# A change to a kernel

A Trainium2 kernel in raw Bass. Each change is traced through the code before it is run; then its result is given, and at the end why.

## The inputs

From the reference program:

~~~python
D_MODEL = 2048
BATCH = 1
SEQ = 256
DEPTH = 1
POOL_WINDOWS = (2, 4, 8, 16)
POOL_GROUPS = 4
POOL_GROUP_DIM = D_MODEL // 16
POOL_WIDTH = POOL_GROUPS * POOL_GROUP_DIM
GDN_HEAD_DIM = 128
GDN_HEADS = (3 * D_MODEL // 8) // GDN_HEAD_DIM
GDN_WIDTH = GDN_HEADS * GDN_HEAD_DIM
GDN_CONV = 4
GDN_CHUNK = 64
LRU_BLOCK_DIM = 128
LRU_WIDTH = D_MODEL - POOL_WIDTH - GDN_WIDTH
LRU_BLOCKS = LRU_WIDTH // LRU_BLOCK_DIM
LRU_CONV = 4
LRU_C = 8.0
IN_SIZES = (POOL_WIDTH, GDN_WIDTH, GDN_WIDTH, GDN_WIDTH, GDN_WIDTH, GDN_HEADS, GDN_HEADS, LRU_WIDTH, LRU_WIDTH)
IN_COLS = POOL_WIDTH + 4 * GDN_WIDTH + 2 * GDN_HEADS + 2 * LRU_WIDTH
D_FF = 3 * D_MODEL
FFN_CONV = 3
EPS = 1e-6
DEPTH_2 = 2
CHUNK = 64
Q_BLOCK = 128
N_BRANCH = 3
BRANCH_WIDTH = D_MODEL // 2
A_NOPE = 128
A_ROPE = 64
A_V = 128
A_HEADS = BRANCH_WIDTH // A_V
A_Q_RANK = D_MODEL // 4
A_KV_RANK = D_MODEL // 8
A_ROPE_THETA = 10000.0
B_DK = 64
B_DV = 128
B_HEADS = BRANCH_WIDTH // B_DV
B_ROT = B_DK // 4
def setup_inputs(seed=0):
    out = dict(first_inputs(seed))
    for name, value in second_inputs(seed + 1).items():
        if name != "x":
            out[name + "_2"] = value
    return out
def setup_inputs(seed=0):
    import zlib
    import numpy as np
    out = dict(_drawn_inputs(seed))
    spreads = {}
    factors = {'norm1_w': 3.225,
     'pool_b': 8.0,
     'gdn_norm_w': 5.776,
     'lru_conv_b': 2.809,
     'lru_ba': 8.0,
     'lru_bx': 8.0,
     'norm2_w': 3.378,
     'g_pre_2': 4.1,
     'a_g_cq_2': 8.0,
     'a_g_ckv_2': 8.0,
     'a_g_q_2': 8.0,
     'a_g_k_2': 8.0,
     'b_g_q_2': 8.0,
     'b_g_k_2': 8.0,
     'b_g_sub_2': 8.0,
     'c_g_q_2': 8.0,
     'c_g_k_2': 8.0,
     'c_rel_bias_2': 4.687}
    for name, (base, spread) in spreads.items():
        noise = np.random.default_rng([zlib.crc32(name.encode()), seed]).standard_normal(out[name].shape)
        drawn = base * np.exp(spread * noise) if base else spread * noise
        out[name] = jnp.asarray(drawn.astype(out[name].dtype))
    for name, factor in factors.items():
        out[name] = (out[name] * factor).astype(out[name].dtype)
    return out
~~~

## The kernel

This version passes the check below. Parts that the changes do not touch are left out, as marked.

~~~python
from contextlib import ExitStack
import concourse.bass as bass
import numpy as np
from concourse import mybir
F32 = mybir.dt.float32
F32R = mybir.dt.float32r
ALU = mybir.AluOpType
ACT = mybir.ActivationFunctionType
LN_EXP = "natural_log_exp_and_others"
GELU_TANH = "gelu_apprx_tanh_and_others"
SIGMOID = "sigmoid_and_others"
P = 128
# ... lines 13 to 30 left out
NH = 8
# ... lines 32 to 62 left out
def first_constants():
# ... lines 64 to 67 left out
    for b in (1, 2, 4, 8, 16, 32):
        pair = t // (2 * b)
        low = ((pair[:, None] == pair[None, :]) & ((t // b)[:, None] % 2 == 1) & ((t // b)[None, :] % 2 == 0))
# ... lines 71 to 82 left out
        S = Semaphores(nc)
# ... lines 84 to 207 left out
def first_block(nc, t, ctx, S, g):
# ... lines 209 to 217 left out
    with ExitStack() as scope:
# ... lines 219 to 278 left out
        pd, py = sig, pre
# ... lines 280 to 350 left out
        def _(act):
# ... lines 352 to 575 left out
            def ffn_third(third, last):
                n0 = B_FFN + third * FFN_BODIES
                with act.Fori(0, 8) as i:
                    n = n0 + i
                    for s in range(2):
                        pair = third * 16 + 2 * i + s
                        split_hi(act, n, 2 * s + 1)
                        act.wait_ge(S["ff_u"], pair + 1)
                        act.wait_ge(S[f"ff_prod{s}"], third * 8 + i)
                        act.activation(fg[:, s, :], pre[:, s, :], ACT.Copy,
                                       scale=vec("ffn_conv", 3 * pair + 2)).then_inc(S["ftap0"], 1)
                        act.wait_ge(S["fconv"], 2 * pair + 2)
# ... lines 588 to 609 left out
        def _(dve):
# ... lines 611 to 982 left out
            def ffn_third(third, last):
                n0 = B_FFN + third * FFN_BODIES
                with dve.Fori(0, 8) as i:
                    n = n0 + i
                    for s in range(2):
                        pair = third * 16 + 2 * i + s
                        split_lo(dve, n, 2 * s + 1)
                        dve.wait_ge(S["unit_done"], 4 * n + 2 * s + 1)
                        dve.wait_ge(S["fconv"], 2 * pair)
                        scaled(dve, pre[:, s, :], bank[0]).then_inc(S["ff_u"], 1)
                        dve.wait_ge(S["ftap0"], pair + 1)
                        for d in (1, 2):
                            if d > 1:
                                dve.wait_ge(S["fconv"], 2 * pair + d - 1)
                            dve.scalar_tensor_tensor(fg[:, s, d:], pre[:, s, 0:SEQ - d], vec("ffn_conv", 3 * pair + 2 - d),
# ... lines 998 to 1005 left out
                        dve.wait_ge(S["ff_v"], pair + 1)
                        dve.wait_ge(S["ff_gelu"], pair + 1)
# ... lines 1008 to 1027 left out
        def _(pe):
# ... lines 1029 to 1221 left out
            def ffn_third(third, last):
                n0 = B_FFN + third * FFN_BODIES
                with pe.Fori(0, 8) as i:
                    n = n0 + i
                    for s in range(2):
                        pair = third * 16 + 2 * i + s
                        at_least(pe, "ff_u", pair)
# ... lines 1229 to 1231 left out
                        pe.wait_ge(S["ff_v"], pair)
# ... lines 1233 to 1254 left out
L_PRE, L_A, L_B, L_C, L_OUT, L_BODIES = 0, 2, 6, 22, 46, 50
# ... lines 1256 to 1262 left out
BR_A, BR_B, BR_C = 0, 1, 2
# ... lines 1264 to 1284 left out
def hybrid_layers(nc, t, out, ctx, S, g):
# ... lines 1286 to 1293 left out
    with ExitStack() as scope:
# ... lines 1295 to 1440 left out
        def _(pool):
            pool.memset(qk[:, 0:2, :], 0.0).then_inc(S["qk_zero"], 1)
# ... lines 1443 to 1480 left out
        def _(act):
# ... lines 1482 to 1535 left out
            def pair_hooks(l, j, k):
                T, pair = head_no(l, BR_A, 2 * j), l * (NH // 2) + j
# ... lines 1538 to 1576 left out
            def pair_body(l, i, hooks):
                n, pair = base(l) + L_A + i, l * (NH // 2) + i
                T = head_no(l, BR_A, 2 * i)
                for b in range(4):
                    split_hi(act, n + (b + 1) // 4, (b + 1) % 4, {1: UQ, 2: HALF}.get(b, UNIT))
                    hooks(b)
                    if b == 3:
                        act.wait_ge(S["qr_ss"], pair + 1)
                        act.activation(ors, m[1][:, SEQ:2 * SEQ], ACT.Ln, bias=eps[:, 0:1], scale=1.0 / 64).then_inc(S["qr_ln"], 1)
                        act.wait_ge(S["qr_ln"], pair + 1)
# ... lines 1587 to 1696 left out
                    way_out(i, False)
                if l + 1 < NL:
                    factor_act(act, 2 * l + 9, l + 2, rn[:, :])
        @block.vector
        def _(dve):
            def final_factor():
                dve.wait_ge(S["norm_r"], 6)
                dve.scalar_tensor_tensor(rn[:, :], m[0][:, SEQ:2 * SEQ], 1.0 / D, r1, ALU.mult, ALU.mult).then_inc(S["final_ms"], 1)
                dve.wait_ge(S["final_ms"], 1)
                dve.tensor_tensor(rn[:, :], rn[:, :], r1, ALU.mult).then_inc(S["final_ms"], 1)
                dve.wait_ge(S["norm_r"], 8)
                dve.tensor_tensor(rn[:, :], rn[:, :], r1, ALU.mult).then_inc(S["norm_r"], 1)
            def z_one(T, e):
                dve.wait_ge(S["z_e"], T + 1)
                dve.tensor_scalar(sig[:, e, :], sig[:, e, :], 1e18, 1.0, ALU.min, ALU.add).then_inc(S["z_1p"], 1)
            def norm(l, br, T, B, e):
                dve.wait_ge(S["h_rs"], T + 1)
                dve.wait_ge(S["score0"], T)
                gk = vec(l, ("ak_n", "bk", "ck_h")[br])
                gi = (0, 2, 3)[br]
                q_dst, k_dst = (rope[:, 0, :], rope[:, 1, :]) if br == BR_B else (qk[:, 3, :], qk[:, 2, :])
                dve.scalar_tensor_tensor(q_dst, pre[:, e, :], gq[:, gi:gi + 1], rs[:, 0, :], ALU.mult, ALU.mult).then_inc(S["qk_n"], 1)
                dve.scalar_tensor_tensor(k_dst, pre[:, 3 + e, :], gk, rs[:, 1, :], ALU.mult, ALU.mult).then_inc(S["qk_n"], 1)
            def rotate(T, B):
                dve.wait_ge(S["score1"], B)
                dve.wait_ge(S["qk_n"], 2 * T + 2)
                dve.memset(stat[:, 3, 2:3], 0.0)
                dve.stream_shuffle(rs, rope, B_PARTNERS).then_inc(S["b_rot"], 1)
                dve.wait_ge(S["b_rot"], B + 1)
                dve.tensor_tensor(rs, rs, sin_b.unsqueeze(1).broadcast_to([P, 2, SEQ]), ALU.mult).then_inc(S["b_sin"], 1)
                dve.tensor_tensor(rope, rope, cos_b.unsqueeze(1).broadcast_to([P, 2, SEQ]), ALU.mult).then_inc(S["b_cos"], 1)
                dve.wait_ge(S["b_sin"], B + 1)
                dve.wait_ge(S["b_cos"], B + 1)
                for k, r in enumerate((slice(0, 64), slice(64, P))):
                    dve.tensor_tensor(qk[r, k, :], rope[r, 0, :], rs[r, 0, :], ALU.add).then_inc(S["b_rope"], 1)
                dve.tensor_tensor(qk[:, 2, :], rope[:, 1, :], rs[:, 1, :], ALU.add).then_inc(S["b_rope"], 1)
            def maxima(br, T, B):
                dve.wait_ge(S["p_tr"], T)
                for c in range(2 if br == BR_B else 1):
                    cnt = B if c else T
                    dve.wait_ge(S[f"score{c}"], cnt + 1)
                    if br == BR_C:
                        dve.wait_ge(S["bias_ok"], B + 1)
                    msk = bias_t if br == BR_C else mask
                    dve.memset(stat[:, 3, c:c + 1], 0.0)
                    for k, (a, b) in enumerate(((0, P), (P, 3 * P))):
                        ins = dve.tensor_tensor_reduce(sc[:, c, a:b], m[3 + c][:, a:b], msk[:, a:b], 1.0, -3.0e38, ALU.add,
                                                       ALU.max, stat[:, 2, 2 * c + k:2 * c + k + 1])
                        ins.then_inc(S[f"max{c}"], 1)
                    dve.wait_ge(S[f"max{c}"], 2 * cnt + 2)
                    dve.tensor_scalar(stat[:, 0, 2 * c:2 * c + 2], stat[:, 2, 2 * c:2 * c + 2], -1.0, None, ALU.mult).then_inc(S[f"neg_max{c}"], 1)
            def divide(br, T, B):
                dve.wait_ge(S["prob0"], 2 * T + 2)
                if br == BR_B:
                    dve.wait_ge(S["prob1"], 2 * B + 2)
                nstat = 4 if br == BR_B else 2
                dve.reciprocal(stat[:, 2, 0:nstat], stat[:, 1, 0:nstat]).then_inc(S["recip"], 1)
                dve.wait_ge(S["recip"], T + 1)
                if br == BR_B:
                    dve.tensor_scalar(stat[:, 2, 2:4], stat[:, 2, 2:4], lam[:, 4:5], None, ALU.mult).then_inc(S["b_lam"], 1)
                    dve.wait_ge(S["b_lam"], B + 1)
                for k, (a, b) in enumerate(((0, P), (P, 3 * P))):
                    dve.tensor_scalar(sc[:, 0, a:b], sc[:, 0, a:b], stat[:, 2, k:k + 1], None, ALU.mult).then_inc(S["p_norm"], 1)
                if br == BR_B:
                    dve.wait_ge(S["p_norm"], 2 * T + 2)
                    for k, (a, b) in enumerate(((0, P), (P, 3 * P))):
                        dve.scalar_tensor_tensor(sc[:, 0, a:b], sc[:, 1, a:b], stat[:, 2, 2 + k:3 + k], sc[:, 0, a:b],
                                                 ALU.mult, ALU.add).then_inc(S["b_diff"], 1)
            def gate_out(br, T, B, e):
                dve.wait_ge(S["o_mm"], T + 1)
                dve.wait_ge(S["lo_out"], T)
                dve.wait_ge(S["hi_out"], T)
                if br == BR_B:
                    dve.wait_ge(S["b_rs"], B + 1)
                    dve.scalar_tensor_tensor(oy[:, :], m[2][:, 0:SEQ], gq[:, 4:5], ors, ALU.mult, ALU.mult).then_inc(S["b_on"], 1)
                    dve.wait_ge(S["b_on"], B + 1)
                dve.wait_ge(S["z_silu"], T + 1)
                dve.tensor_tensor(oy[:, :], oy[:, :] if br == BR_B else m[2][:, 0:SEQ], zs[:, e, :], ALU.mult).then_inc(S["o_gated"], 1)
            def out_lo(T, slot):
                dve.wait_ge(S["hi_out"], T + 1)
# ... lines 1777 to 1790 stand in the diff
            def pair_hooks(l, j, k):
                T, pair = head_no(l, BR_A, 2 * j), l * (NH // 2) + j
                if k == 0:
                    norm(l, BR_A, T, None, 0)
                    pair_rope(pair)
                elif k == 1:
                    norm(l, BR_A, T + 1, None, 1)
                    maxima(BR_A, T, None)
                    divide(BR_A, T, None)
                elif k == 2:
                    maxima(BR_A, T + 1, None)
                    divide(BR_A, T + 1, None)
                else:
                    gate_out(BR_A, T, None, 0)
            def pair_tail(l, j, k):
                T = head_no(l, BR_A, 2 * j)
                if k == 0:
                    out_lo(T, place(BR_A, 2 * j))
                    gate_out(BR_A, T + 1, None, 1)
                elif k == 1:
                    out_lo(T + 1, place(BR_A, 2 * j + 1))
            def head_hooks(l, br, j, k):
                T, B = head_no(l, br, j), b_no(l, j)
# ... lines 1814 to 1820 stand in the diff
                    maxima(br, T, B)
                else:
                    divide(br, T, B)
            def head_tail(l, br, j, k):
                T, B = head_no(l, br, j), b_no(l, j)
                if k == 2:
                    gate_out(br, T, B, 0)
                elif k == 3:
                    out_lo(T, place(br, j))
            def pair_body(l, i, hooks):
                n, pair = base(l) + L_A + i, l * (NH // 2) + i
                for b in range(4):
                    if b < 3:
                        split_lo(dve, n, b + 1, {1: UQ, 2: HALF}.get(b, UNIT))
                        hooks(b)
                    else:
                        split_lo_part(dve, n + 1, 0, 0)
                        hooks(b)
                        split_lo_part(dve, n + 1, 0, 1)
                    if b in (1, 2):
                        z_one(head_no(l, BR_A, 2 * i + b - 1), b - 1)
                    elif b == 3:
# ... lines 1843 to 1848 stand in the diff
            def head_body(l, br, i, hooks):
                n, T = base(l) + (L_B, L_C)[br - 1] + i, head_no(l, br, i)
                for b in range(4):
                    split_lo(dve, n + (b + 1) // 4, (b + 1) % 4)
                    hooks(b)
                    if b < 2:
                        first_b = br == BR_B and isinstance(i, int) and i == 0 and b == 0
                        dve.wait_ge(S["qk_n"], 2 * T - 2 if first_b else 2 * T)
                    elif b == 2:
                        dve.wait_ge(S["v_tr"], v_no(l, br, i))
                    else:
                        at_least(dve, "z_silu", T)
                    evict(dve, n, b, pre[:, (0, 3, 5, 7)[b], :])
            def comb_body(l, br, i, hooks, split_y=False):
                n = base(l) + L_COMB[br] + i
                for b in range(4):
                    split_lo(dve, n + (b + 1) // 4, (b + 1) % 4, (HALF, UNIT)[b % 2])
                    hooks(b)
                    s = b // 2
                    if b % 2 == 0:
                        dve.wait_ge(S["bank1"], 2 * (n - N_FIRST) + s - 1)
                        evict(dve, n, b, sg[:, s, :])
                        if shares_unit(br, i):
                            dve.wait_ge(S["gate_e"], shared_gate_no(l, br, i, s) + 1)
                            dve.tensor_scalar(sg[:, s, :], sg[:, s, :], 1e18, 1.0, ALU.min, ALU.add).then_inc(S["gate_1p"], 1)
                        continue
                    dve.wait_ge(S["gate_sig"], gate_no(l, br, i, s) + 1)
                    dve.wait_ge(S["unit_done"], 4 * n + b + 1)
                    j = bass.ds(2 * i + s, 1)
                    if br == BR_A:
                        dve.tensor_tensor(y[:, j, :], sg[:, s, :].unsqueeze(1), bank[1][:, 0:SEQ].unsqueeze(1), ALU.mult).then_inc(S["bank1"], 1)
                    else:
                        dve.tensor_tensor(yt[:, s, :], sg[:, s, :], bank[1][:, 0:SEQ], ALU.mult).then_inc(S["bank1"], 1)
                        dve.wait_ge(S["bank1"], 2 * (n - N_FIRST) + s + 1)
                        dve.tensor_tensor(y[:, j, :], y[:, j, :], yt[:, s, :].unsqueeze(1), ALU.add).then_inc(S["y_done"], 1)
                if split_y:
                    dve.wait_ge(S["y_done"], l * 2 * KT + KT + 2 * i + 2)
                    dve.wait_ge(S["y_hi"], 6 * l + i + 1)
                    two = bass.ds(2 * i + 8, 2)
                    dve.tensor_tensor(mid[:, two, SEQ:2 * SEQ], y[:, bass.ds(2 * i, 2), :], mid[:, two, 0:SEQ].bitcast(F32),
                                      ALU.subtract).then_inc(S["y_lo"], 1)
            for l in range(NL):
                n0 = base(l)
                def gains():
                    dve.wait_ge(S["v2_in"], 16)
                    dve.wait_ge(S["lam0_in"], 16)
                    for k, (name, scale) in enumerate((("aq_n", A_SCALE), ("aq_r", A_SCALE), ("bq", B_SCALE), ("cq_h", C_SCALE))):
                        dve.tensor_scalar(gq[:, k:k + 1], vec(l, name), scale, None, ALU.mult).then_inc(S["gq"], 1)
                    dve.tensor_scalar(gq[:, 4:5], vec(l, "bsub"), lam0[:, l, 1:2], None, ALU.mult).then_inc(S["gq"], 1)
                    lv = vec(l, "lam")
                    dve.tensor_tensor(lam[:, 0:2], lv[:, 0:4:2], lv[:, 1:4:2], ALU.mult).then_inc(S["lam_p"], 1)
                def lambdas():
                    dve.wait_ge(S["lam_e"], l + 1)
                    dve.tensor_tensor(lam[:, 4:5], lam[:, 3:4], lam[:, 2:3], ALU.subtract).then_inc(S["lam_d"], 1)
                    dve.wait_ge(S["lam_d"], 2 * l + 1)
                    dve.tensor_tensor(lam[:, 4:5], lam[:, 4:5], lam0[:, l, 0:1], ALU.subtract).then_inc(S["lam_d"], 1)
                    dve.wait_ge(S["lam_d"], 2 * l + 2)
                def latent_normed(part):
                    dve.wait_ge(S["lat_rs"], 3 * l + part + 1)
                    gains_of = (vec(l, "cq"), vec(l, "ckv"), vec(l, "ak_r"))[part]
                    at, n = LATENT[part]
                    for k in range(n):
                        dve.scalar_tensor_tensor(y[:, 8 + at + k, :], y[:, at + k, :], gains_of[:, k:k + 1], lat_rs[:, part, :],
                                                 ALU.mult, ALU.mult).then_inc(S["lat_n"], 1)
                def latent_lo(part):
                    at, n = LATENT[part]
                    two = slice(LAT + at, LAT + at + n)
                    dve.wait_ge(S["lat_hi"], 2 * l + part + 1)
                    dve.wait_ge(S["lat_n"], 7 * l + at + n)
                    dve.tensor_tensor(mid[:, two, SEQ:2 * SEQ], y[:, 8 + at:8 + at + n, :], mid[:, two, 0:SEQ].bitcast(F32),
                                      ALU.subtract).then_inc(S["lat_lo"], 1)
                for b in range(8):
                    n = n0 + b // 4
                    split_lo(dve, n0 + (b + 1) // 4, (b + 1) % 4, {5: HALF, 6: HALF}.get(b, UNIT))
                    if b == 0:
                        if l == 0:
                            final_factor()
                        dve.wait_ge(S["norm_r"], 2 * l + 9)
                    elif b == 1:
                        gains()
# ... lines 1929 to 1981 left out
        def _(pe):
# ... lines 1983 to 2028 left out
            def pair_hooks(l, j, k):
                T, pair = head_no(l, BR_A, 2 * j), l * (NH // 2) + j
                if k == 0:
                    norm(T)
                elif k == 1:
# ... lines 2034 to 2037 left out
                    pe.wait_ge(S["qr_rope"], 2 * pair + 2)
# ... lines 2039 to 2066 left out
            def pair_body(l, i, hooks):
                n, pair = base(l) + L_A + i, l * (NH // 2) + i
                for b in range(4):
                    hooks(b)
                    if b == 3:
                        pe.wait_ge(S["qr_sq"], pair + 1)
# ... lines 2073 to 2251 left out
~~~

## The check

Each version is built for the chip and then run in the instruction-level simulator with its race detector on. The run must end, and the outputs must be finite and agree with the reference within bounds. A version can fail by a data race, a semaphore race, a deadlock, NaN or inf, wrong values, a read of memory that it has not written, or a refusal by the build. The simulator fills memory that was never written with NaN and refuses most reads of bytes that still belong to an earlier tile. The race detector takes semaphore waits and drains, with what follows from them, as order. Queue order serves between TensorE's matmuls and transposes, except in the row-tile case below; on another engine it does not order a compute instruction's write after an earlier compute instruction's read, whatever the distance. It also counts as data races, when nothing orders them, two engines on one PSUM bank and 32-partition quadrant, reads included; two matmuls from different row tiles of one tiling mode into one bank and quadrant; and two Pool instructions in which different Q7 cores both read or both write the same 16 partitions, the cores being counted from each operand's start partition. A wait on an engine's compute instruction covers its earlier compute instructions. Most reads of SBUF or PSUM bytes last written under another tensor's name are refused, padding included.

## Change 1, to the kernel above

~~~diff
--- before.py
+++ after.py
@@ -1777,14 +1777,15 @@
                 dve.wait_ge(S["o_gated"], T + 1)
                 dve.tensor_tensor(mid[:, slot, SEQ:2 * SEQ], oy[:, :].unsqueeze(1), mid[:, slot, 0:SEQ].bitcast(F32),
                                   ALU.subtract).then_inc(S["lo_out"], 1)
-            def pair_rope(pair):
-                dve.wait_ge(S["qk_zero"], 1)
+            def pair_turn(pair):
                 dve.wait_ge(S["qr_n"], pair + 1)
                 dve.memset(stat[:, 3, 2:3], 0.0)
                 dve.stream_shuffle(rope[:, 1, :], rope[:, 0, :], A_PARTNERS).then_inc(S["qr_rot"], 1)
                 dve.wait_ge(S["qr_rot"], pair + 1)
                 dve.tensor_tensor(rope[:, 1, :], rope[:, 1, :], sin_a, ALU.mult).then_inc(S["qr_s"], 1)
                 dve.tensor_tensor(rope[:, 0, :], rope[:, 0, :], cos_a, ALU.mult).then_inc(S["qr_s"], 1)
+            def pair_rope(pair):
+                dve.wait_ge(S["qk_zero"], 1)
                 dve.wait_ge(S["qr_s"], 2 * pair + 2)
                 for k, r in enumerate((slice(0, 64), slice(64, P))):
                     dve.tensor_tensor(qk[r, k, :], rope[r, 0, :], rope[r, 1, :], ALU.add).then_inc(S["qr_rope"], 1)
@@ -1814,7 +1815,6 @@
                 if k == 0:
                     norm(l, br, T, B, 0)
                     z_one(T, 0)
-                elif k == 1:
                     if br == BR_B:
                         rotate(T, B)
                 elif k == 2:
@@ -1843,6 +1843,7 @@
                         dve.wait_ge(S["qr_rs"], pair + 1)
                         dve.wait_ge(S["qr_pre"], pair + 1)
                         dve.scalar_tensor_tensor(rope[:, 0, :], pre[:, 2, :], gq[:, 1:2], ors, ALU.mult, ALU.mult).then_inc(S["qr_n"], 1)
+                        pair_turn(pair)
                     if b < 2:
                         at_least(dve, "z_silu", head_no(l, BR_A, 2 * i))
                         evict(dve, n, b, pre[:, 7 + b, :])
~~~

### Trace

1. The hunks, in order.
 - Hunk 1 splits `pair_rope(pair)`. The new `pair_turn` waits `qr_n`, clears `stat[:, 3, 2:3]`, shuffles `rope[:, 0, :]` into `rope[:, 1, :]` (`qr_rot`), and multiplies by `sin_a` and `cos_a` (`qr_s`). The rest keeps `qk_zero`, `qr_s`, and the adds into `qk[r, k, :]` (`qr_rope`).
 - Hunk 2 drops `elif k == 1:` in `head_hooks`, so `rotate(T, B)` for BR_B runs at k == 0, after `norm` and `z_one`. It touches `rs`, `rope`, `qk[:, 0:3]`, `b_rot`, `b_sin`, `b_cos`, `b_rope`.
 - Hunk 3 calls `pair_turn(pair)` in `pair_body` at b == 3, right after the write of `rope[:, 0, :]`.

2. Hunk 1 and 3, count of `pair_turn` against `pair_rope`. `pair_body` uses `pair = l * (NH // 2) + i`; the hook uses `l * (NH // 2) + j`. Each pair body writes rope for pair i, and `pair_rope(pair)` runs once per pair in a later hook. So `qr_rot` rises once and `qr_s` twice per pair; `qr_s >= 2 * pair + 2` matches.

3. Does the early turn overwrite rope that something still reads? In pair_body i, `hooks(3)` precedes it and is the hook set of pair i-1, whose `pair_rope(i-1)` ran at hooks k == 0. Its adds read `rope[r, 0, :]` and `rope[r, 1, :]` on the same engine, incrementing `qr_rope`. Queue order does not order a later write after an earlier read here. The write of `rope[:, 0, :]` was at this position before, so it needed coverage already. The shuffle write of `rope[:, 1, :]` now sits after `wait_ge(S["qr_n"], pair + 1)`, whose producer is a later vector instruction than the adds; a wait on an engine's compute instruction covers its earlier compute instructions. Closed.

4. `stat[:, 3, 2:3]` has only the memsets visible on it: pair_turn and rotate write column 2, maxima writes columns c = 0 or 1. Two memsets on one queue are separated by waits on `qr_n`, `max`, and similar. No other access to column 2 is printed.

5. Are `sin_a` and `cos_a` read before being loaded? At pair 0 the first turn now comes at b == 3 of body 0 instead of the next body's hook 0. Any load wait for these is not in the moved lines nor in the old `pair_rope`; the old function waited only `qk_zero` and `qr_n`. The loads and the earlier waits are left out, so nothing can be rested on them. In any case `qr_rs` and `qr_pre` stand first.

6. The last pair and branch B. After the last pair body the first B body runs with the pair's hooks, where `pair_rope` reads rope at k == 0. Branch B's `norm` writes `rope[:, 0, :]` and `rope[:, 1, :]` only in the hooks of the next body. Between them are maxima waits, which cover the adds. At the layer's change, A's write of rope follows C's bodies, so B's readers are long covered.

7. Hunk 2: `rotate` at k == 0. Its first wait is `dve.wait_ge(S["score1"], B)`, meaning the previous B head's second scores are read. For T of B = 1, that head's `maxima` ran in the previous body's hook, itself waiting `score1 >= 1`; closed for deadlock. `qk_n >= 2 * T + 2` is met by the norm just issued.

8. What reads `rs`, `rope` and `qk` around it? `norm` reads `rs[:, 0, :]` and `rs[:, 1, :]`; `rotate` shuffles into `rs` after `qk_n`, so those reads are complete. ScalarE writes `rs` before `h_rs`; the next head's write must wait for rotate's reads of `rs`, as it already had to when rotate ran at k == 1, and rotate now runs earlier.

9. `qk[:, 0:2]` and `qk[:, 2, :]`: previous readers are TensorE scores. `score1 >= B` covers both B score groups of the head before, TensorE completing in order. For B = 0 of a layer, the wait is on an old count; the last pair's qk readers are score0. `norm` has `dve.wait_ge(S["score0"], T)`, T counting all heads, so the last A score is complete.

10. Does moving rotate ahead of body work stop a cycle? After `hooks(0)`, `head_body` waits `qk_n >= 2 * T` and evicts `pre[:, 0, :]`. Rotate needs nothing from that body: `score1 >= B` belongs to the earlier head, `qk_n` is the vector engine's own. `pair_turn` waits only on `qr_n` and `qr_rot`, also its own. Neither adds a cross-engine wait that depends on later vector work.

11. Consumers: TensorE waits `qr_rope >= 2 * pair + 2`, unchanged. For B it presumably waits `b_rope` in left-out lines; an earlier producer meets a count no worse.

12. `ors` and PSUM: pair_turn reads only rope and the constants. Operands are SBUF, with partitions unchanged.

13. Forecast: riskiest is the early shuffle into `rope[:, 1, :]`; `dve.wait_ge(S["qr_n"], pair + 1)` closes it. The version should pass.

Verdict before the run: it passes the check (chance of passing: 82 in 100).

### Result

The version deadlocked.

~~~text
DeadlockException: Deadlock detected!
simulate(): machine quiescent with 5 timeline(s) still parked — deadlock:
  Core 0: ACT waits for DVE, DVE waits for ACT.
  The program has branches, so an instruction said to be still to come may never run.
  Core 0: ACT is stuck at I-8143 (EventSemaphore, just before kernel.py:1499): bank1 (Sem105) is 14 and must be >= 15. DVE I-11051 (TensorTensor, kernel.py:169) would add 1, but comes 10 instructions after I-11036, where DVE is stuck; 86 more instructions would add to it.
  Core 0: DVE is stuck at I-11036 (EventSemaphore, just before kernel.py:1753): prob0 (Sem156) is 16 and must be >= 18. ACT I-8153 (Activation, kernel.py:1517) would add 1, but comes 7 instructions after I-8143, where ACT is stuck; 35 more instructions would add to it.
  Core 0: PE is stuck at I-15903 (EventSemaphore, just before kernel.py:143): bank1 (Sem105) is 14 and must be >= 15. ACT I-9286 (Activation, kernel.py:1602) would add 1, but comes 563 instructions after I-8143, where ACT is stuck; 86 more instructions would add to it.
  Core 0: PL is stuck at I-7558 (RegisterAlu, just before kernel.py:1465): z_sig (Sem116) is 9 and must be >= 10. ACT I-8218 (Activation, kernel.py:1496) would add 1, but comes 35 instructions after I-8143, where ACT is stuck; 16 more instructions would add to it.
  Core 0: SP is stuck at I-24754 (FusedRegOps, just before kernel.py:108): lo_done (Sem112) is 462 and must be >= 464. DVE I-11053 (TensorTensor, kernel.py:127) would add 1, but comes 11 instructions after I-11036, where DVE is stuck; 347 more instructions would add to it.
~~~

## Trying a fix

DVE is stuck before kernel.py:1753 with `prob0` at 16 and 18 needed: the first wait of `divide`, `2 * T + 2`, at T = 8. Branch A's NH = 8 heads are T = 0 to 7, so this is the first B head. Deleting `elif k == 1:` left `if k == 0`, `elif k == 2`, `else`, so k == 1 now falls into `else` and calls `divide` before the `maxima` of k == 2. DVE's product on `bank1`, which ACT awaits (14, needs 15), stands 10 instructions behind that wait; ACT's `prob0` activation stands 7 behind ACT's wait. PE, PL and SP wait on these two. A repair can leave k == 1 empty and `divide` only at k == 3. Naming 3 in the branch does this for B and C; `pair_hooks` has all its cases.

~~~diff
--- before.py
+++ after.py
@@ -1820,5 +1820,5 @@
                 elif k == 2:
                     maxima(br, T, B)
-                else:
+                elif k == 3:
                     divide(br, T, B)
             def head_tail(l, br, j, k):
~~~

With `elif k == 3:`, each B and C head gets `maxima` at k == 2 and one `divide` at k == 3, as before the change, so the cycle over `prob0` and `bank1` is gone and `recip` again rises once per head. The early `rotate` and `pair_turn` stay. The run never reached the first `rotate`, so a race on `rs`, `rope` or `qk` with left-out readers could still show; its waits on `qk_n`, `score0` and `score1` make that unlikely. Chance of passing: 85 in 100.

The patched version passed the check.

The run confirms the cure: the patched version passed, though it was not run on a chip. It keeps all of the change and adds no order; neither early move was tested alone. "The run never reached the first `rotate`" is false: k == 0 precedes the stuck `divide`. The `score0` wait is `norm`'s. "DVE's product" is unsupported: the message says only TensorTensor, at a left-out line. The "left-out readers" were a guess.

## Why change 1 failed

The deciding rule is the code's branch order plus in-order waits: an index that matches no test goes to `else`, and an engine held at a wait cannot reach its later increments. Before the change `elif k == 1:` caught that index for B and C alike, and for C it did nothing. A chip would hang too: the Trainium skill's hang guide lists unsatisfiable semaphore waits as a cause.

The trace in hindsight. Step 1 described hunk 2 as "drops `elif k == 1:` in `head_hooks`, so `rotate(T, B)` for BR_B runs at k == 0". That is only half of the edit: it never asked what k == 1 does afterwards, although `head_body` calls `hooks(b)` for b in range(4).

Step 10, "Neither adds a cross-engine wait that depends on later vector work", holds for `rotate` and `pair_turn`, the two calls it names, but leaves out the third call that the edit adds. That call waits on ACT ahead of the same head's `maxima` and ahead of the body's `evict`. Writing out k = 0, 1, 2, 3 against the new chain would have shown it.

Steps 7 to 9 examined `rotate` alone, and step 11 guessed at a `b_rope` wait that is not printed. Step 7 is wrong that `score1 >= B` means the scores are read: `maxima` waits `score1` before it reads them, so the count says that they are made. Step 5 is wrong that the old function waited only `qk_zero` and `qr_n`: the diff shows waits on `qr_rot` and `qr_s` too. Neither slip bears on the deadlock. Step 13 took the early shuffle for the riskiest point, and its forecast, "The version should pass", is false. The patched version keeps both early moves and passes.

To carry over. When a change removes an `elif` branch test from a chain that ends in `else`, evaluate the chain for every index the caller passes, and check the waits of whatever the orphaned index now reaches.
